# A change to a kernel

A Trainium2 kernel in raw Bass. Each change is traced through the code before it is run; then its result is given, and at the end why.

## The inputs

From the reference program:

~~~python
D_MODEL = 1024
BATCH = 1
SEQ = 256
DEPTH = 1
CHUNK = 64
EPS = 1e-6
ATTN_HEAD_DIM = 64
ATTN_WIDTH = D_MODEL // 2
ATTN_HEADS = ATTN_WIDTH // ATTN_HEAD_DIM
LEFT_CHUNKS = 8
BAND = (LEFT_CHUNKS + 1) * CHUNK
REL_CLIP = 128
N_REL = 2 * REL_CLIP + 1
DN_HEAD_DIM = 128
DN_WIDTH = D_MODEL - ATTN_WIDTH
DN_HEADS = DN_WIDTH // DN_HEAD_DIM
CONV_WIDTH = 4
MIX_WIDTH = ATTN_WIDTH + DN_WIDTH
IN_PROJ_WIDTH = 3 * ATTN_WIDTH + 4 * DN_WIDTH + 2 * DN_HEADS
PEER_HEADS = 8
PEER_KEY_DIM = 256
PEER_HALF = PEER_KEY_DIM // 2
N_KEYS = 128
N_EXPERTS = N_KEYS * N_KEYS
PEER_TOPK = 16
PEER_BLOCK = 128
HG_HEADS = 8
HG_DK = 128
HG_DV = 128
HG_KEY_WIDTH = HG_HEADS * HG_DK
HG_WIDTH = HG_HEADS * HG_DV
SB_HEADS = 16
SB_DH = 64
SB_WIDTH = SB_HEADS * SB_DH
SB_BLOCK = 128
FF_HIDDEN = (8 * D_MODEL + 3 * 256 - 1) // (3 * 256) * 256
IN_SPLITS = (HG_KEY_WIDTH, HG_KEY_WIDTH, HG_WIDTH, HG_WIDTH, SB_WIDTH, SB_WIDTH, SB_WIDTH, D_MODEL, D_MODEL)
IN_WIDTH = sum(IN_SPLITS)
def setup_inputs(seed=0):
    out = dict(first_inputs(seed))
    for name, value in second_inputs(seed + 1).items():
        if name != "x":
            out[name + "_2"] = value
    return out
def setup_inputs(seed=0):
    import zlib
    import numpy as np
    out = dict(_drawn_inputs(seed))
    spreads = {}
    factors = {'norm1_gain': 5.356,
     'attn_q_gain': 8.0,
     'attn_k_gain': 8.0,
     'attn_out_gain': 23.629,
     'dn_a_log': 3.118,
     'dn_out_gain': 7.685,
     'norm2_gain': 10.959,
     'peer_query_gain': 13.057,
     'norm1_gain_2': 3.928,
     'hg_out_norm_2': 107.8,
     'sb_q_norm_2': 40.235,
     'sb_k_norm_2': 36.854,
     'norm2_gain_2': 14.806}
    for name, (base, spread) in spreads.items():
        noise = np.random.default_rng([zlib.crc32(name.encode()), seed]).standard_normal(out[name].shape)
        drawn = base * np.exp(spread * noise) if base else spread * noise
        out[name] = jnp.asarray(drawn.astype(out[name].dtype))
    for name, factor in factors.items():
        out[name] = (out[name] * factor).astype(out[name].dtype)
    return out
~~~

## The kernel

This version passes the check below. Parts that the changes do not touch are left out, as marked.

~~~python
from contextlib import ExitStack
import concourse.bass as bass
from concourse import mybir
F32 = mybir.dt.float32
F32R = mybir.dt.float32r
U32 = mybir.dt.uint32
ALU = mybir.AluOpType
ACT = mybir.ActivationFunctionType
AX = mybir.AxisListType.X
P = 128
D = 1024
KT = D // P
S = 256
TT = S // P
# ... lines 15 to 21 left out
O_CONST = 0
O_GATE2 = 1536
O_X_HI = O_GATE2 + D
O_X_LO = O_X_HI + KT * S
# ... lines 26 to 37 left out
    def add(self, count, source, cols, turned=False):
# ... lines 39 to 80 left out
    def __init__(self, eng, sem, done=0):
        self.eng, self.sem, self.done = eng, sem, done
# ... lines 83 to 94 left out
def build(nc, A, out):
    with ExitStack() as ctx:
        lead = ctx.enter_context(nc.sbuf_tensor("lead", [P, O_R], F32))
        mem = ctx.enter_context(nc.sbuf_tensor("mem", [P, WORDS - O_R], F32))
        mem_base = nc.sbuf_base - 4 * WORDS
        ps = ctx.enter_context(nc.psum_tensor("ps", [P, 8, 512], F32))
        psf = ps[:, :, :].rearrange("p b n -> p (b n)")
# ... lines 102 to 109 left out
        def sem(name):
            stage_sems.append(nc.alloc_semaphore(name))
            return stage_sems[-1]
# ... lines 113 to 116 left out
        def at(off, *shape):
            n = 1
            for s in shape:
                n *= s
            v = lead[:, off:off + n] if off < O_R else mem[:, off - O_R:off - O_R + n]
            if len(shape) == 2:
                v = v.rearrange("p (a b) -> p a b", b=shape[1])
            elif len(shape) == 3:
                v = v.rearrange("p (a b c) -> p a b c", b=shape[1], c=shape[2])
            return v
        def wide(ap, n):
            return ap.unsqueeze(2).to_broadcast([ap.shape[0], ap.shape[1], n])
        ident = at(O_CONST, P)
        ones = at(O_CONST + 128, P)
        anti = at(O_CONST + 256, P)
        upper = at(O_CONST + 384, P)
        strict_low = at(O_CONST + 512, P)
# ... lines 134 to 137 left out
        eps = at(O_CONST + 1152, 1)
        tiny = at(O_CONST + 1160, 160)
# ... lines 140 to 269 left out
        def transposes(pe, pairs):
            for o, i in pairs:
                last = pe.transpose(o, i, ident[0:i.shape[0], 0:i.shape[0]])
            return last
# ... lines 274 to 278 left out
        def turned_hi(act, s_t, s_hi, b0=0, o_hi=O_X_HI):
            for q in range(4):
                act.wait_ge(s_t, b0 + q + 1)
                act.copy(atr(o_hi, KT * S)[:, q * 512:(q + 1) * 512], ps[:, b0 + q, :]).then_inc(s_hi, 1)
# ... lines 283 to 288 left out
        O_MODS = O_R + TT * D
        O_S = O_MODS + 6 * D
# ... lines 291 to 300 left out
        O_CV = O_BA + 96
        LEAD = 3
        conv_in = at(O_CV, 12, S + LEAD)
        O_A = O_CV + 12 * (S + LEAD) + 4
        conv = at(O_S, 12, S)
        O_B = O_A + TT * D
# ... lines 307 to 310 left out
        FILLS = len(fill_at)
        fill_tiles = [at(o, D) for o in fill_at]
        order = [KT, KT + 1] + list(range(KT)) + list(range(KT + 2, 3 * KT))
        PE_SUMS = (2, KT + 2)
        TAIL_SUMS = 21
        late_tiles = [at(O_R + (4 + i) * D, D) for i in range(KT)]
        gate_row = at(O_P1 + N_P1 + 512, 512)
        gate_bias = at(O_P1 + N_P1, 512)
        s_fill = [lasting_sem(f"fill_loaded{i}") for i in range(FILLS)]
        gate_turned = at(O_R + 4 * D, P)[0:KT]
        s_mod = lasting_sem("mod_tile_done")
        def load_fills(sp, first, last):
            for p in range(first, last):
                if p >= FILLS:
                    sp.wait_ge(s_mod, p - FILLS + 1)
                j, half = divmod(2 * ADA + order[p], 2)
                sp.dma_start(fill_tiles[p % FILLS], A["w_ada"][j][:, half * D:(half + 1) * D])\
                    .then_inc(s_fill[p % FILLS], 16)
        def fill_mods(dve, first, last):
            for p in range(first, last):
                dve.wait_ge(s_fill[p % FILLS], 16 * (p // FILLS + 1))
# ... lines 332 to 339 stand in the diff
                    mm = pe.matmul(ps[h * 64:(h + 1) * 64, 7, :], c_wide[:, k, :],
                                   fill_tiles[p % FILLS][:, h * 512:(h + 1) * 512], start=k == 0, stop=k == KT - 1)
                mm.then_inc(s_mod, 1)
        def load_late(sp, i):
            sp.dma_start(late_tiles[i], A["w_ada"][(5 * KT + i) // 2][:, i % 2 * D:(i % 2 + 1) * D]).then_inc(s_late, 16)
        def late_mod(dve, i):
# ... lines 346 to 348 left out
            dve.scalar_tensor_tensor(out=v, in0=v, scalar=1.0, in1=c_row, op0=ALU.mult, op1=ALU.mult,
                                     accum_out=mod_cols[:, 5 * KT + i:5 * KT + i + 1]).then_inc(s_mod, 1)
# ... lines 351 to 353 left out
        def load_gate(eng, row):
            eng.wait_ge(s_grow, 16)
            eng.dma_start(row, gate_rows.to_broadcast([P, D])).then_inc(s_grow, 16)
        def norm_roots(act, rows, src, s_sq, s_src=None):
            for tt in range(TT):
                if s_src is not None:
                    act.wait_ge(s_src, tt + 1)
                act.activation(rows[:, tt, :], src[:, tt, :], ACT.Square, accum_out=tiny[:, tt:tt + 1]).then_inc(s_sq, 1)
# ... lines 362 to 365 left out
        class Norm:
            def __init__(self, tag, rows, src, scale, shift=None, full=None, bank0=4):
                self.bank0 = bank0
                self.rows, self.src, self.scale, self.shift, self.full = rows, src, scale, shift, full
                (self.s_inv, self.s_h, self.s_t, self.s_full, self.s_hi, self.s_lo) = (sem(f"{tag}_{n}") for n in (
                    "inverse", "rows", "transposed", "full", "hi", "lo"))
            def inverse(self, dve):
                dve.reciprocal(tiny[:, 4:6], tiny[:, 2:4]).then_inc(self.s_inv, 1)
                dve.wait_ge(self.s_inv, 1)
                dve.tensor_scalar(self.rows[:, 0, :], self.src[:, 0, :], tiny[:, 4:5], None, ALU.mult).then_inc(self.s_h, 1)
            def other_row(self, act):
                act.wait_ge(self.s_inv, 1)
                act.activation(self.rows[:, 1, :], self.src[:, 1, :], ACT.Identity, scale=tiny[:, 5:6]).then_inc(self.s_h, 1)
# ... lines 379 to 383 left out
            def hi(self, act, q):
                act.wait_ge(self.s_t, q + 1)
                for k in (2 * q, 2 * q + 1):
                    act.activation(x_hi[:, k, :], self.bank(k), ACT.Identity, scale=self.scale[:, k:k + 1],
                                   bias=0.0 if self.shift is None else self.shift[:, k:k + 1]).then_inc(self.s_hi, 1)
# ... lines 389 to 406 left out
        class FirstNorm(Norm):
            def __init__(self, tag, rows, src, scale, shift, full, turned, first):
                super().__init__(tag, rows, src, scale, shift, full)
                self.turned, self.first = turned, first
                self.s_out, self.s_col = sem(f"{tag}_turned_out"), sem(f"{tag}_columns")
# ... lines 412 to 416 left out
            def columns(self, act, k):
                act.wait_ge(mod_used, 2 * k + 2)
                act.activation(self.shift[:, k:k + 1], mod_cols[:, k:k + 1], ACT.Identity, bias=mod_bias[:, k:k + 1])
                act.activation(self.scale[:, k:k + 1], mod_cols[:, KT + k:KT + k + 1], ACT.Identity,
                               scale=gain_cols[:, 0, k:k + 1], bias=self.first[:, k:k + 1]).then_inc(self.s_col, 1)
            def parts(self, act, k):
                act.wait_ge(self.s_out, k // 2 + 1)
                act.wait_ge(self.s_col, k + 1)
                for o, s in ((x_hi, self.s_hi), (self.full, self.s_full)):
                    act.activation(o[:, k, :], self.turned[:, k, :], ACT.Identity, scale=self.scale[:, k:k + 1],
                                   bias=self.shift[:, k:k + 1]).then_inc(s, 1)
# ... lines 428 to 432 left out
        class Turn:
            def __init__(self, tag, rows):
                self.rows = rows
                self.s_t, self.s_hi, self.s_lo = (sem(f"{tag}_{n}") for n in ("transposed", "hi", "lo"))
# ... lines 437 to 457 left out
        HA, DA = 8, 64
        mix = at(O_A, TT, D)
        qkT = at(O_B, HA, S)
        prob = at(O_B + 4096, HA, 384)
        probT = at(O_B + 4096 + 3072, 3 * HA, P)
        O_BT = O_B + 4096 + 6144
        bias_r = at(O_BT, HA, 2 * P)
        qk_gain = at(O_CONST + 1520, 2)
        att_gain = at(O_BT + 2048 + 128, 512)
# ... lines 467 to 482 left out
        heads = lambda tt, first: p1[:, tt, first * DA:(first + HA) * DA].rearrange("p (h d) -> p h d", d=DA)
        with nc.Block() as block:
# ... lines 485 to 568 left out
            def add_tap(dve, step, j, i):
                if i == 1:
                    dve.wait_ge(s_tap0, 2 * j + 2)
                for t in range(4 * j, 4 * j + 4):
                    one = dve.scalar_tensor_tensor(out=conv[:, t, :], in0=conv_in[:, t, i:i + S],
                                                   scalar=taps[:, i * 12 + t:i * 12 + t + 1], in1=conv[:, t, :],
                                                   op0=ALU.mult, op1=ALU.add)
                step(one)
# ... lines 577 to 584 left out
            def _(dve):
                def mods(k):
                    dve.wait_ge(landed[n_ada[k] % SLOTS], st.landed_value(n_ada[k]))
                    for i in range(2):
                        v = st.words(n_ada[k], i * D, D)
                        dve.scalar_tensor_tensor(out=v, in0=v, scalar=1.0, in1=c_row, op0=ALU.mult, op1=ALU.mult,
                                                 accum_out=mod_cols[:, i * KT + k:i * KT + k + 1]).then_inc(mod_used, 1)
# ... lines 592 to 663 left out
            def _(act):
# ... lines 665 to 670 left out
                act.activation(c_row, c_row, ACT.Silu).then_inc(s_csil, 1)
# ... lines 672 to 684 left out
                act.copy(ba_hi, w_ba).then_inc(s_bah, 1)
                def empty(b, c):
                    act.copy(*out_of(b, c)).then_inc(s_bank_a, 1)
# ... lines 688 to 695 left out
                def square(tt, first):
# ... lines 697 to 699 left out
                    act.activation(squares[:, tt, cols], p1[:, tt, cols], ACT.Square).then_inc(s_sq, 1)
# ... lines 701 to 758 left out
        HD = 4
        U = TT * HD
        HP = P // 2
        ends = ((slice(0, HP), slice(0, HP)), (slice(HP, P), slice(HP, P)))
        lev = at(O_P1, 6, P)
        unit_blocks = at(O_P1 + 6 * P, 1, HP)
        s_lv, s_upper = sem("dn_level_steps"), sem("dn_upper_decay")
        O_H = O_MODS
        zsil = p1[:, :, 3 * 512:4 * 512]
        dn_par = at(O_X_LO + 1024, 16)
        dn_gain = at(O_X_LO + 1040, P)
        gb = at(O_X_LO + 1184, 12, U)
        g_, beta_, gc_, eg_, egk_, tmp_, beg_ = (gb[:, i, :] for i in range(7))
        ab = ba.rearrange("p t (b h) -> p t b h", b=2)
        by_tile = lambda v: v.rearrange("p (t h) -> p t h", h=HD)
        g_wide = at(O_B + 2048, U, P)
        Dm, DT, gcB = (at(O_CV + i * 1024, U, P) for i in range(3))
        qk_roots = at(O_H, 2, 4 * S)
# ... lines 777 to 787 stand in the diff
        with nc.Block() as block:
            @block.sync
# ... lines 790 to 797 stand in the diff
                level_masks(pool, lev, 6, s_lv, False)
                for rows, cols in ends:
                    pool.tensor_copy(unit_blocks[rows, 0, :], ident[rows, cols])
                pool.tensor_copy(lev[HP:P, :, 0:HP], lev[HP:P, :, HP:P])
            @block.vector
            def _(dve):
                step = Steps(dve, s_dv)
                vstep = Steps(dve, s_vtap)
                for b in range(0, 4, 2):
# ... lines 807 to 818 stand in the diff
                    dve.wait_ge(s_sc, half + 1)
                    for i, v in enumerate((ps[:, b0 + 2, :].rearrange("p (h t) -> p h t", t=P),
                                           ps[:, b0:b0 + 2, :].rearrange("p b (h t) -> p h b t", t=S))):
                        o = tiny[:, 96 + i * 8 + half * 4:100 + i * 8 + half * 4]
                        one = dve.tensor_reduce(o.rearrange("p (h b) -> p h b", b=2) if i else o, v, AX, ALU.max)
# ... lines 824 to 830 stand in the diff
                        .then_inc(s_ptv, 1)
                dve.wait_ge(s_gl, 1)
                step(dve.scalar_tensor_tensor(out=tmp_, in0=gc_, scalar=0.0, in1=tmp_, op0=ALU.max, op1=ALU.add))
                step(dve.scalar_tensor_tensor(out=by_tile(g_), in0=by_tile(tmp_), scalar=-1.0,
                                              in1=dn_par[:, 8:12].unsqueeze(1).to_broadcast([P, TT, HD]),
                                              op0=ALU.mult, op1=ALU.mult))
                step(dve.tensor_scalar(g_, g_, -110.0, None, ALU.max))
                dve.tensor_copy(g_wide, wide(g_, P)).then_inc(s_g, 1)
                dve.wait_ge(s_ge, 3)
                step(dve.tensor_scalar(beta_, beta_, 1.0, None, ALU.add))
# ... lines 841 to 864 stand in the diff
                    act.wait_ge(s_tr, b + 1)
                    act.activation(qkT[:, 2 * b:2 * b + 2, :], ps[:, turn_bank[b], :].rearrange("p (a t) -> p a t", t=S),
                                   ACT.Identity, scale=qk_gain[:, 1:2]).then_inc(s_ev_a, 1)
                act.activation(conv[:, 0:8, :], conv[:, 0:8, :], ACT.Silu).then_inc(s_silu, 1)
# ... lines 869 to 875 stand in the diff
                    act.wait_ge(s_diff, half + 1)
                    for hd in range(half * 4, half * 4 + 4):
                        b0, n = score_bank[half], hd % 4
                        for i, (a, b, v) in enumerate(((0, P, ps[:, b0 + 2, n * P:(n + 1) * P]),
                                                       (P, 384, ps[:, b0 + n % 2, n // 2 * S:(n // 2 + 1) * S]))):
                            n = i * 8 + hd
                            one = act.activation(prob[:, hd, a:b], v, ACT.Exp, bias=tiny[:, 96 + n:97 + n],
                                                 accum_out=tiny[:, 112 + n:113 + n])
                    one.then_inc(s_exp, 1)
                    if half == 0:
                        act.wait_ge(s_silu, 1)
                        act.activation(at(O_H, 8 * S), conv[:, 0:8, :].rearrange("p a t -> p (a t)"), ACT.Square).then_inc(s_sq, 1)
                act.wait_ge(s_ge, 1)
# ... lines 889 to 905 stand in the diff
                    b0, n = score_bank[hd // 4], hd % 4
                    return ps[:, b0 + 2, n * P:(n + 1) * P], ps[:, b0 + n % 2, n // 2 * S:(n // 2 + 1) * S]
                def biases(hd):
                    b0, b1 = bias_r[:, hd, 0:P], bias_r[:, hd, P:2 * P]
# ... lines 910 to 913 left out
                def products(half):
# ... lines 915 to 925 left out
                        product(n, True)
                    pe.wait_ge(s_even, half + 1)
                    product(1, False)
# ... lines 929 to 935 stand in the diff
                                     p1[:, tt, (b % 2 * 4 + b // 2 * 2 + j) * P:(b % 2 * 4 + b // 2 * 2 + j + 1) * P])
                                    for j in range(2) for tt in range(TT)]).then_inc(s_tr, 1)
                for hd in range(4):
                    biases(hd)
                pe.wait_ge(s_ev_v, 1)
                pe.wait_ge(s_ev_a, 1)
                products(0)
                pe.wait_ge(s_ev_v, 2)
                pe.wait_ge(s_ev_a, 2)
                for hd in range(4, 8):
                    biases(hd)
# ... lines 947 to 964 stand in the diff
                            mm = pe.matmul(o, probT[:, 3 * hd + tt + j, :],
                                           p1[:, j, 2 * 512 + hd * DA:2 * 512 + (hd + 1) * DA],
                                           start=j == 0, stop=j == tt)
# ... lines 968 to 977 stand in the diff
        TI_all = at(O_C + 3 * 1024, U, P)
        XC, XL = (at(O_C + 4 * 1024 + i * 512, U, HP) for i in range(2))
        L, LOW = (at(O_C + 5 * 1024 + i * 512, U, HP) for i in range(2))
        AT = at(O_C + 6 * 1024, U, P)
        vnew = at(O_C + 7 * 1024, U, P)
        wT = at(O_X_LO, HD, P)
        kdec = at(O_X_LO + 512, HD, P)
# ... lines 985 to 988 left out
        (s_zero, s_gbias, s_gexp, s_diff, s_dexp, s_beg, s_tk, s_kk, s_L, s_dv) = (sem("dn_" + n) for n in (
            "inverse_cleared", "gate_bias_loaded", "gate_exps", "differences", "decays", "beta_decay",
            "k_transposed", "grams", "lower", "steps"))
        with nc.Block() as block:
            @block.sync
            def _(sp):
                for h in range(2):
# ... lines 996 to 1002 stand in the diff
                pool.wait_ge(s_zero, 1)
                pool.wait_ge(s_dexp, 2)
                pool.affine_select(out=DT, in_=DT, compare_op=ALU.is_ge, fill=0.0, base=0, pattern=[[0, U], [1, P]],
                                   channel_multiplier=-1).then_inc(s_upper, 1)
            @block.scalar
            def _(act):
                act.activation(eg_, gc_, ACT.Exp).then_inc(s_gexp, 1)
                act.activation(qgT, gcB[:, HD:U, :], ACT.Exp).then_inc(s_gexp, 1)
                act.wait_ge(s_diff, 2)
                act.activation(Dm, Dm, ACT.Exp).then_inc(s_dexp, 1)
                act.activation(DT, DT, ACT.Exp).then_inc(s_dexp, 1)
                act.activation(egk_[:, 0:HD], egk_[:, 0:HD], ACT.Exp).then_inc(s_gexp, 1)
                act.wait_ge(s_tk, 1)
                act.wait_ge(s_beg, 1)
                kt = psf[:, 2048:3072].rearrange("p (u t) -> p u t", t=P)
                for u in range(U):
                    act.activation(kbg[:, u, :], kt[:, u, :], ACT.Identity, scale=beg_[:, u:u + 1])
# ... lines 1020 to 1028 stand in the diff
                step(dve.tensor_tensor(Dm, wide(gc_, P), gcB, ALU.subtract))
                dve.tensor_scalar(DT, Dm, -1.0, 0.0, ALU.mult, ALU.min).then_inc(s_diff, 1)
                dve.wait_ge(s_diff, 1)
                dve.tensor_tensor(egk_[:, 0:HD], gcB[:, 0:HD, P - 1], gc_[:, 0:HD], ALU.subtract)
# ... lines 1033 to 1052 stand in the diff
                for b in range(2):
                    for u in range(U):
# ... lines 1055 to 1064 stand in the diff
            return v[:, 4 * a:4 * a + 4, :].rearrange("p u t -> p (u t)")
        s_osq2 = sem("delta_out_squares")
        s_vt, s_vb, s_gb = (sem(n) for n in ("dn_v_turned", "dn_v_scaled", "gate1_spread"))
        s_C, s_xp, s_xe, s_y, s_T, s_gz, s_diag = (sem("inv_" + n) for n in (
            "level_part", "x_product", "x_copied", "update_product", "updated", "gain_gate", "diagonal_set"))
        (s_u, s_ue, s_uT, s_w, s_wT, s_st, s_ste, s_wS, s_vn, s_o, s_oe, s_std, s_dv) = (sem("delta_" + n) for n in (
            "u", "u0_copied", "u1_copied", "w", "w_copied", "state", "state_copied", "w_state", "v_new", "out",
            "out_sums", "out_std", "steps"))
        with nc.Block() as block:
# ... lines 1074 to 1077 left out
            def _(pool):
                for i in range(6):
                    if i == 4:
                        pool.wait_ge(s_T, 2)
                    elif i > 4:
# ... lines 1083 to 1088 stand in the diff
                one.then_inc(s_gz, 1)
            @block.tensor
            def _(pe):
                def blocks(bank, u, left, right):
                    for rows, _ in ends:
# ... lines 1094 to 1101 stand in the diff
                        mm = blocks(4 + a, u, Cm[0][:, u, :], unit_blocks[:, 0, :])
                    mm.then_inc(s_y, 1)
                for i in range(1, 6):
                    pe.wait_ge(s_C, i + 1)
                    for a in range(2):
                        pe.wait_ge(s_T, 2 * (i - 1) + a + 1)
                        for u in range(4 * a, 4 * a + 4):
                            mm = blocks(a, u, Cm[i % 4][:, u, :], TI[:, u, :])
                        mm.then_inc(s_xp, 1)
                    for a in range(2):
                        pe.wait_ge(s_xe, 2 * (i - 1) + a + 1)
                        for u in range(4 * a, 4 * a + 4):
# ... lines 1114 to 1119 stand in the diff
                mm.then_inc(s_xp, 1)
                pe.wait_ge(s_xe, 11)
                for u in range(U):
                    mm = pe.matmul(ps[0:HP, 2, u * HP:(u + 1) * HP], T[0:HP, u, :], XL[0:HP, u, :], start=True, stop=True)
# ... lines 1124 to 1139 left out
                mm.then_inc(s_o, 1)
# ... lines 1141 to 1150 left out
                mm.then_inc(s_o, 1)
                pe.wait_ge(s_uT, 1)
                pe.wait_ge(s_gbias, 32)
                for h in range(2):
                    pe.matmul(ps[:, h, :], ones[h * 64:h * 64 + 1, :], gate_row[h * 64:h * 64 + 1, :], start=True, stop=False)
                for h in range(2):
                    mm = pe.matmul(ps[:, h, :], ones[h * 64:h * 64 + 1, :], gate_bias[h * 64:h * 64 + 1, :], start=False, stop=True)
# ... lines 1158 to 1172 stand in the diff
                act.wait_ge(s_xp, 11)
                act.copy(XL[0:HP, :, :], ps[0:HP, 0, :].rearrange("p (u t) -> p u t", t=HP)).then_inc(s_xe, 1)
                for rows, cols in ends:
                    act.copy(TI_all[rows, :, cols], TI[rows, :, :]).then_inc(s_diag, 1)
                act.wait_ge(s_w, 1)
                act.copy(wT, ps[:, 2, :].rearrange("p (u t) -> p u t", t=P)).then_inc(s_wT, 1)
                act.wait_ge(s_st, 1)
                act.copy(state, ps[:, 3, :].rearrange("p (u t) -> p u t", t=P)).then_inc(s_ste, 1)
                load_roots(act)
                for tt in range(TT):
                    act.wait_ge(s_oe, tt + 1)
                    for u in range(4 * tt, 4 * tt + 4):
                        one = act.activation(at(O_C + u * P, P), mix[:, tt, 512 + u % 4 * P:512 + (u % 4 + 1) * P], ACT.Square,
                                             accum_out=tiny[:, u:u + 1])
                    one.then_inc(s_osq2, 1)
                    act.wait_ge(s_osq2, tt + 1)
                    act.activation(tiny[:, 8 + 4 * tt:12 + 4 * tt], tiny[:, 4 * tt:4 * tt + 4], ACT.Sqrt, bias=eps,
                                   scale=1.0 / P).then_inc(s_std, 1)
# ... lines 1191 to 1194 left out
            def _(dve):
                step = Steps(dve, s_dv)
                for i in range(6):
                    for a in range(2):
                        dve.wait_ge(s_y, 2 * i + a + 1)
                        if i:
                            dve.wait_ge(s_T, 2 * i)
                        v = half_columns(flat_half(T, a), i, 0)
                        w = half_columns(flat_half(Cm[0], a) if i == 0 else ps[:, 2 + a, 0:256], i, 0)
                        dve.tensor_tensor(v, v, w, ALU.subtract)
# ... lines 1205 to 1210 stand in the diff
                                  ALU.mult).then_inc(s_T, 1)
                fill_mods(dve, PE_SUMS[1] + 7, PE_SUMS[1] + 9)
                dve.wait_ge(s_u, 1)
                dve.tensor_copy(vnew[:, 0:HD, :], ps[:, 0, :].rearrange("p (u t) -> p u t", t=P)).then_inc(s_ue, 1)
                dve.tensor_copy(vnew[:, HD:U, :], ps[:, 1, :].rearrange("p (u t) -> p u t", t=P)).then_inc(s_uT, 1)
# ... lines 1216 to 1218 left out
                dve.wait_ge(s_o, 1)
# ... lines 1220 to 1224 left out
                for tt in range(TT):
                    if tt:
                        dve.wait_ge(s_o, 2)
# ... lines 1228 to 1234 left out
        def rows_stage(tag, seg, chunks, upto, left, dve_part, turn=None, act_after=None, first=None, last=None, beside=None):
            s_steps, s_rows = sem(f"{tag}_steps"), sem(f"{tag}_rows_done")
# ... lines 1237 to 1293 left out
        def product_rows(tt, j=0):
            return psf[:, j * 2048 + tt * D:j * 2048 + (tt + 1) * D]
        O_TMP = O_C
        s_xsum, s_xsq = sem("x1_rows"), sem("x1_squares")
# ... lines 1298 to 1303 left out
        s_cols = sem("mods_added")
        def mods_beside_rows(dve, i):
            if i in (5, 7, 9):
                fill_mods(dve, TAIL_SUMS + (i - 5) // 2, TAIL_SUMS + (i - 3) // 2)
            elif i == 12:
                cols = mod_cols[:, 3 * KT:5 * KT]
                dve.wait_ge(s_mod, 3 * KT)
# ... lines 1311 to 1321 left out
        NH, KD, NK, TOP = 8, 256, 128, 16
# ... lines 1323 to 1344 left out
        (s_ld, s_qa, s_qv, s_sq, s_std, s_qn, s_kt, s_kto, s_t, s_tv, s_ta, s_sc, s_scv, s_sca, s_dv) = (
            sem("query_" + n) for n in (
                "params", "rows_act", "rows_dve", "squares", "std", "normed", "keys_transposed", "keysT", "transposed",
                "qT_dve", "qT_act", "scores", "scores_dve", "scores_act", "steps"))
        norm2 = Norm("norm2", h, x, norm_scale, norm_shift, at(O_P1, KT, S))
        with nc.Block() as block:
# ... lines 1351 to 1394 left out
            def _(dve):
                step = Steps(dve, s_dv)
                def scale(c):
# ... lines 1398 to 1424 left out
            def _(act):
                def roots(c):
                    act.wait_ge(s_qa, c + 1)
                    act.wait_ge(s_qv, c + 1)
                    for i in range(4):
                        tt, hd, n = i // 2, 2 * c + i % 2, 4 * c + i
                        act.activation(at(O_Q - 4096 + n * KD, KD), qrows[:, tt, hd * KD:(hd + 1) * KD], ACT.Square,
                                       accum_out=tiny[:, n:n + 1]).then_inc(s_sq, 1)
                    act.wait_ge(s_sq, 4 * c + 4)
                    act.activation(tiny[:, 32 + 4 * c:36 + 4 * c], tiny[:, 4 * c:4 * c + 4], ACT.Sqrt, bias=eps,
                                   scale=1.0 / KD).then_inc(s_std, 1)
# ... lines 1436 to 1459 left out
        (s_G, s_st, s_route, s_dv, s_e, s_gn, s_t, s_pt, s_o1, s_o2, s_gm, s_ge) = (sem("experts_" + n) for n in (
            "gelu", "acts_stored", "routed", "steps", "exp", "normed", "picks_transposed", "picksT", "onehot1",
            "onehot2", "gate_product", "gate_out"))
# ... lines 1463 to 1771 left out
        (s_bank_v, s_bank_a, s_par, s_lv, s_lt, s_lm, s_le, s_sg, s_f, s_kx, s_ln, s_scan, s_zero) = (
            sem("proj2_" + n) for n in (
                "bank_out_dve", "bank_out_act", "params", "level_steps", "logits_transposed", "logits_shifted",
                "logits_exp", "sigmoids", "forget", "inputs", "log_forget", "cumulated", "scores_zero"))
        s_lb = sem("proj2_logits_out")
        (s_d, s_e, s_z, s_m, s_p, s_dv, s_cross, s_o, s_oc, s_osq, s_ostd, s_oinv, s_gate) = (
            sem("hgrn_" + n) for n in (
                "exponents", "exps", "scaled", "level_product", "level_taken", "steps", "cross_copied", "out", "out_copied",
                "out_squares", "out_std", "out_inverse", "out_gate"))
# ... lines 1781 to 1786 left out
        with nc.Block() as block:
# ... lines 1788 to 1802 left out
            def _(pe):
# ... lines 1804 to 1892 left out
                def heads(j):
# ... lines 1894 to 1977 left out
            def _(dve):
# ... lines 1979 to 2025 left out
                def scale(i, part):
# ... lines 2027 to 2197 left out
            def _(act):
# ... lines 2199 to 2221 left out
                def out_squares():
                    act.wait_ge(s_oc, 2)
                    act.wait_ge(s_sum, 4)
                    for i in range(2 * HH):
                        tt, hd = divmod(i, HH)
                        one = act.activation(at(O_L + 128 + NB + i * P, P), p2[:, tt, hd * P:(hd + 1) * P], ACT.Square,
                                             accum_out=tiny[:, i:i + 1])
# ... lines 2229 to 2231 left out
                def take_qk(j):
                    for b in (1, 3):
                        act.wait_ge(s_tr, 4 * j + b + 1)
                        v = ps[0:SD, 4 + b, :].rearrange("p (a t) -> p a t", t=S)
                        if b == 1:
                            act.wait_ge(s_col, 1)
                            for a in range(2):
                                one = act.activation(qkT[j % 2][:, 2 + a, :], v[:, a, :], ACT.Identity,
                                                     scale=qk_col[:, 2, 4 * j + 2 + a:4 * j + 3 + a])
# ... lines 2241 to 2465 left out
    arrays, A = {}, {}
# ... lines 2467 to 2483 left out
        A[name] = nc.dram_tensor(f"in_{name}", a.shape, mybir.dt.from_np(a.dtype), kind="ExternalInput").ap()
# ... lines 2485 to 2488 left out
~~~

## The check

Each version is built for the chip and then run in the instruction-level simulator with its race detector on. The run must end, and the outputs must be finite and agree with the reference within bounds. A version can fail by a data race, a semaphore race, a deadlock, NaN or inf, wrong values, a read of memory that it has not written, or a refusal by the build. The simulator fills memory that was never written with NaN and refuses most reads of bytes that still belong to an earlier tile. The race detector takes semaphore waits and drains, with what follows from them, as order. Queue order serves between TensorE's matmuls and transposes, except in the row-tile case below; on another engine it does not order a compute instruction's write after an earlier compute instruction's read, whatever the distance. It also counts as data races, when nothing orders them, two engines on one PSUM bank and 32-partition quadrant, reads included; two matmuls from different row tiles of one tiling mode into one bank and quadrant; and two Pool instructions in which different Q7 cores both read or both write the same 16 partitions, the cores being counted from each operand's start partition. A wait on an engine's compute instruction covers its earlier compute instructions. Most reads of SBUF or PSUM bytes last written under another tensor's name are refused, padding included.

## Change 1, to the kernel above

~~~diff
--- before.py
+++ after.py
@@ -332,8 +332,9 @@
                 v = fill_tiles[p % FILLS]
                 dve.scalar_tensor_tensor(out=v, in0=v, scalar=1.0, in1=c_row, op0=ALU.mult, op1=ALU.mult,
                                          accum_out=mod_cols[:, 2 * ADA + order[p]:2 * ADA + order[p] + 1]).then_inc(s_mod, 1)
-        def gate_sums(pe):
-            for p in range(*PE_SUMS):
+        def gate_sums(pe, first, last):
+            pe.wait_ge(s_mod, PE_SUMS[0])
+            for p in range(first, last):
                 k = order[p]
                 pe.wait_ge(s_fill[p % FILLS], 16 * (p // FILLS + 1))
                 for h in range(2):
@@ -777,11 +778,13 @@
         score_bank = (3, 0)
         turn_bank = (0, 1, 2, 6)
         prob_bank = (3, 4, 5, 0, 1, 2)
+        s_gain_dn, s_fit = sem("dn_gain_loaded"), sem("dn_decay_fit")
+        fit = at(O_B + 512 + 4 * 1024, U, P)
         s_par_dn, s_silu, s_sq, s_ssum = (sem("dn_" + n) for n in ("params", "silu", "squares", "norms"))
-        s_tr, s_ev_v, s_ev_a, s_sc, s_diff, s_exp, s_pt, s_ptv, s_o, s_on, s_osq, s_ostd, s_dv = (
+        s_tr, s_ev_v, s_ev_a, s_sc, s_diff, s_exp, s_pt, s_ptv, s_o, s_osq, s_ostd, s_dv = (
             sem("att_" + n) for n in (
                 "qk_transposed", "qkT_dve", "qkT_act", "scores", "shifted", "exp",
-                "probs_transposed", "probT_dve", "heads", "out_rows", "out_squares", "out_std", "steps"))
+                "probs_transposed", "probT_dve", "heads", "out_squares", "out_std", "steps"))
         s_vtap, s_even = sem("dn_v_conv_steps"), sem("att_even_scores")
         s_gpre, s_ge, s_gl, s_g, s_gcm, s_ln, s_root = (sem("dn_" + n) for n in (
             "gate_sum", "gate_exp", "gate_ln", "gate", "cumulated", "norm_ln", "norm_roots"))
@@ -790,8 +793,8 @@
             def _(sp):
                 sp.dma_start(dn_par[:, 0:4], A["dn_a_log"].to_broadcast([P, 4])).then_inc(s_par_dn, 16)
                 sp.dma_start(dn_par[:, 4:8], A["dn_dt_bias"].to_broadcast([P, 4])).then_inc(s_par_dn, 16)
-                sp.dma_start(dn_gain, A["dn_out_gain"].to_broadcast([P, P])).then_inc(s_par_dn, 16)
-                load_fills(sp, FILLS - 1, PE_SUMS[0] + FILLS)
+                sp.dma_start(dn_gain, A["dn_out_gain"].to_broadcast([P, P])).then_inc(s_gain_dn, 16)
+                load_fills(sp, FILLS - 1, PE_SUMS[0] + FILLS + 1)
             @block.gpsimd
             def _(pool):
                 pool.wait_ge(s_tr, 4)
@@ -807,12 +810,11 @@
                     dve.wait_ge(s_tr, b + 1)
                     dve.tensor_scalar(qkT[:, 2 * b:2 * b + 2, :], ps[:, turn_bank[b], :].rearrange("p (a t) -> p a t", t=S),
                                       qk_gain[:, 0:1], None, ALU.mult).then_inc(s_ev_v, 1)
-                dve.wait_ge(s_par_dn, 48)
+                add_tap(dve, vstep, 2, 1)
+                dve.wait_ge(s_par_dn, 32)
                 step(dve.tensor_tensor(by_tile(gc_), ab[:, :, 1, :], dn_par[:, 4:8].unsqueeze(1).to_broadcast([P, TT, HD]), ALU.add))
                 step(dve.tensor_scalar(tmp_, gc_, -1.0, None, ALU.mult))
                 dve.tensor_tensor(tmp_, tmp_, gc_, ALU.max).then_inc(s_gpre, 1)
-                add_tap(dve, vstep, 2, 1)
-                fill_mods(dve, 0, PE_SUMS[0])
                 for half in range(2):
                     hs = slice(half * 4, half * 4 + 4)
                     b0 = score_bank[half]
@@ -824,7 +826,10 @@
                     step(one)
                     less = tiny[:, 96:112].rearrange("p (i h) -> p i h", i=2)[:, :, hs]
                     dve.tensor_scalar(less, less, -1.0, None, ALU.mult).then_inc(s_diff, 1)
-                    add_tap(dve, vstep, 2, 2 + half)
+                    if half == 0:
+                        fill_mods(dve, 0, PE_SUMS[0])
+                    else:
+                        add_tap(dve, vstep, 2, 2)
                 for b in range(6):
                     dve.wait_ge(s_pt, b + 1)
                     dve.tensor_copy(probT[:, 4 * b:4 * b + 4, :], ps[:, prob_bank[b], :].rearrange("p (a t) -> p a t", t=P))\
@@ -841,24 +846,20 @@
                 step(dve.reciprocal(beta_, beta_))
                 dve.wait_ge(s_exp, 2)
                 step(dve.reciprocal(tiny[:, 112:128], tiny[:, 112:128]))
-                dve.wait_ge(s_o, 1)
-                for tt in range(TT):
-                    dve.tensor_tensor(mix[:, tt, 0:512].rearrange("p (h d) -> p h d", d=DA),
-                                      ps[:, 3 + tt, :].rearrange("p (h d) -> p h d", d=DA),
-                                      wide(tiny[:, 112 + 8 * tt:120 + 8 * tt], DA), ALU.mult).then_inc(s_on, 1)
+                dve.tensor_tensor(fit, strict_low.unsqueeze(1).to_broadcast([P, U, P]), wide(beta_, P), ALU.mult).then_inc(s_fit, 1)
+                add_tap(dve, vstep, 2, 3)
                 for i in range(2):
                     v = conv[:, 4 * i:4 * i + 4, :].rearrange("p a t -> p (a t)")
                     dve.wait_ge(s_root, i + 1)
                     dve.scalar_tensor_tensor(out=v, in0=v, scalar=1.0 if i else P ** -0.5, in1=qk_roots[:, i, :],
                                              op0=ALU.mult, op1=ALU.mult)
+                dve.wait_ge(s_o, 1)
+                for tt in range(TT):
+                    dve.tensor_tensor(mix[:, tt, 0:512].rearrange("p (h d) -> p h d", d=DA),
+                                      ps[:, 3 + tt, :].rearrange("p (h d) -> p h d", d=DA),
+                                      wide(tiny[:, 112 + 8 * tt:120 + 8 * tt], DA), ALU.mult)
                 dve.wait_ge(s_gcm, 1)
-                dve.tensor_copy(gcB, psf[:, 2560:3584].rearrange("p (u t) -> p u t", t=P))
-                dve.tensor_copy(gc_, ps[:, 7, 0:U])
-                dve.wait_ge(s_ostd, 1)
-                step(dve.reciprocal(tiny[:, 4:6], tiny[:, 2:4]))
-                for tt in range(TT):
-                    dve.scalar_tensor_tensor(out=mix[:, tt, 0:512], in0=mix[:, tt, 0:512], scalar=tiny[:, 4 + tt:5 + tt],
-                                             in1=att_gain, op0=ALU.mult, op1=ALU.mult)
+                dve.tensor_copy(gc_, ps[:, 2, 0:U])
             @block.scalar
             def _(act):
                 for b in range(1, 4, 2):
@@ -869,7 +870,7 @@
                 act.activation(zsil, zsil, ACT.Silu)
                 act.wait_ge(s_gpre, 1)
                 act.activation(tmp_, tmp_, ACT.Exp, scale=-1.0).then_inc(s_ge, 1)
-                act.wait_ge(s_par_dn, 48)
+                act.wait_ge(s_par_dn, 32)
                 act.activation(dn_par[:, 8:12], dn_par[:, 0:4], ACT.Exp).then_inc(s_ge, 1)
                 act.activation(by_tile(beta_), ab[:, :, 0, :], ACT.Exp, scale=-1.0).then_inc(s_ge, 1)
                 for half in range(2):
@@ -889,17 +890,13 @@
                 act.activation(tmp_, tmp_, ACT.Ln, bias=1.0).then_inc(s_gl, 1)
                 for i in range(2):
                     act.wait_ge(s_ssum, i + 1)
-                    act.activation(qk_roots[:, i, :], psf[:, 3072:4096], ACT.Ln, bias=eps).then_inc(s_ln, 1)
+                    act.activation(qk_roots[:, i, :], psf[:, 2560:3584], ACT.Ln, bias=eps).then_inc(s_ln, 1)
                 for i in range(2):
                     act.wait_ge(s_ln, i + 1)
                     act.activation(qk_roots[:, i, :], qk_roots[:, i, :], ACT.Exp, scale=-0.5).then_inc(s_root, 1)
-                act.wait_ge(s_on, 2)
-                act.wait_ge(s_pt, 6)
-                for tt in range(TT):
-                    act.activation(prob[:, 0:4, 0:P], mix[:, tt, 0:512].rearrange("p (a t) -> p a t", t=P), ACT.Square,
-                                   accum_out=tiny[:, tt:tt + 1]).then_inc(s_osq, 1)
-                    act.wait_ge(s_osq, tt + 1)
-                act.activation(tiny[:, 2:4], tiny[:, 0:2], ACT.Sqrt, bias=eps, scale=1.0 / 512).then_inc(s_ostd, 1)
+                act.wait_ge(s_vtap, 3)
+                act.wait_ge(s_gcm, 1)
+                act.copy(gcB, psf[:, 2560:3584].rearrange("p (u t) -> p u t", t=P))
             @block.tensor
             def _(pe):
                 def places(hd):
@@ -929,7 +926,7 @@
                     product(3, False).then_inc(s_sc, 1)
                 def square_sums(i):
                     for h in range(2):
-                        mm = pe.matmul(ps[:, 6 + h, :], ones, at(O_H, 4, 512)[:, 2 * i + h, :], start=True, stop=True)
+                        mm = pe.matmul(ps[:, 5 + h, :], ones, at(O_H, 4, 512)[:, 2 * i + h, :], start=True, stop=True)
                     mm.then_inc(s_ssum, 1)
                 for b in range(4):
                     transposes(pe, [(ps[:, turn_bank[b], j * S + tt * P:j * S + (tt + 1) * P],
@@ -947,18 +944,19 @@
                 products(1)
                 for b in range(6):
                     if b == 3:
+                        gate_sums(pe, PE_SUMS[0], PE_SUMS[0] + 2)
+                        pe.wait_ge(s_ptv, 3)
                         pe.wait_ge(s_sq, 1)
                         square_sums(0)
                     pe.wait_ge(s_exp, 2 if b >= 3 else 1)
                     transposes(pe, [(ps[:, prob_bank[b], j * P:(j + 1) * P],
                                      prob[:, (4 * b + j) // 3, (4 * b + j) % 3 * P:(4 * b + j) % 3 * P + P])
                                     for j in range(4)]).then_inc(s_pt, 1)
+                pe.wait_ge(s_ln, 1)
+                square_sums(1)
                 for hd in range(HA):
                     if hd % 4 == 0:
                         pe.wait_ge(s_ptv, 6 if hd else 3)
-                    if hd == 4:
-                        pe.wait_ge(s_ln, 1)
-                        square_sums(1)
                     for tt in range(TT):
                         o = ps[:, 3 + tt, hd * DA:(hd + 1) * DA]
                         for j in range(tt + 1):
@@ -968,10 +966,11 @@
                 mm.then_inc(s_o, 1)
                 pe.wait_ge(s_g, 1)
                 pe.wait_ge(s_ln, 2)
-                pe.matmul(ps[:, 7, 0:U], upper, g_, start=True, stop=True)
+                pe.matmul(ps[:, 2, 0:U], upper, g_, start=True, stop=True)
                 for u in range(U):
                     mm = pe.matmul(psf[:, 2560 + u * P:2560 + (u + 1) * P], g_wide[:, u, :], upper, start=True, stop=True)
                 mm.then_inc(s_gcm, 1)
+                gate_sums(pe, PE_SUMS[0] + 2, PE_SUMS[0] + 3)
         O_C = O_B + 512
         kbg, vb = (at(O_C + i * 1024, U, P) for i in range(2))
         T, TI = (at(O_C + 2 * 1024 + i * 512, U, HP) for i in range(2))
@@ -996,7 +995,7 @@
                     sp.dma_start(gate_bias[h * 64:h * 64 + 1, :].rearrange("o (k p) -> o k p", p=P),
                                  A["b_ada"][:, 2 * KT + 4 * h:2 * KT + 4 * h + 4].rearrange("p (o k) -> o k p", o=1))\
                         .then_inc(s_gbias, 16)
-                load_fills(sp, PE_SUMS[0] + FILLS, PE_SUMS[1] + FILLS)
+                load_fills(sp, PE_SUMS[0] + FILLS + 1, PE_SUMS[1] + FILLS)
             @block.gpsimd
             def _(pool):
                 pool.memset(TI_all[HP:P, :, 0:HP], 0.0).then_inc(s_zero, 1)
@@ -1020,9 +1019,6 @@
                 act.wait_ge(s_gexp, 3)
                 for u in range(HD):
                     act.activation(kdec[:, u, :], kt[:, u, :], ACT.Identity, scale=egk_[:, u:u + 1])
-                act.activation(conv[:, 8:12, :], conv[:, 8:12, :], ACT.Silu)
-                act.wait_ge(s_mod, PE_SUMS[1])
-                act.copy(gate_row, ps[:, 7, :])
             @block.vector
             def _(dve):
                 step = Steps(dve, s_dv)
@@ -1033,20 +1029,20 @@
                 dve.tensor_scalar(Dm, Dm, 0.0, None, ALU.min).then_inc(s_diff, 1)
                 dve.wait_ge(s_gexp, 1)
                 dve.tensor_tensor(beg_, beta_, eg_, ALU.mult).then_inc(s_beg, 1)
+                dve.wait_ge(s_zero, 1)
+                dve.tensor_copy(T, unit_blocks.to_broadcast([P, U, HP]))
+                dve.tensor_copy(TI, unit_blocks.to_broadcast([P, U, HP]))
                 dve.wait_ge(s_dexp, 1)
-                step(dve.tensor_tensor(Dm, Dm, strict_low.unsqueeze(1).to_broadcast([P, U, P]), ALU.mult))
-                step(dve.tensor_tensor(Dm, Dm, wide(beta_, P), ALU.mult))
+                step(dve.tensor_tensor(Dm, Dm, fit, ALU.mult))
                 dve.wait_ge(s_kk, 1)
                 gram = psf[:, 0:1024].rearrange("p (u t) -> p u t", t=P)
                 for rows, cols in ends:
                     dve.tensor_tensor(L[rows, :, :], gram[rows, :, cols], Dm[rows, :, cols], ALU.mult)
                 dve.tensor_tensor(LOW[HP:P, :, :], gram[HP:P, :, 0:HP], Dm[HP:P, :, 0:HP], ALU.mult).then_inc(s_L, 1)
-                dve.wait_ge(s_zero, 1)
-                dve.tensor_copy(T, unit_blocks.to_broadcast([P, U, HP]))
-                dve.tensor_copy(TI, unit_blocks.to_broadcast([P, U, HP]))
                 dve.wait_ge(s_gexp, 2)
                 step(dve.tensor_tensor(qgT, qgT, conv[:, 0:4, P:S], ALU.mult))
                 dve.wait_ge(s_upper, 1)
+                dve.wait_ge(s_kk, 2)
                 dve.tensor_tensor(AT, psf[:, 1024:2048].rearrange("p (u t) -> p u t", t=P), DT, ALU.mult).then_inc(s_L, 1)
             @block.tensor
             def _(pe):
@@ -1055,10 +1051,12 @@
                         c, hd = divmod(u, HD)
                         q, k = conv[:, hd, c * P:(c + 1) * P], conv[:, 4 + hd, c * P:(c + 1) * P]
                         mm = pe.matmul(psf[:, b * 1024 + u * P:b * 1024 + (u + 1) * P], k, (k, q)[b], start=True, stop=True)
-                mm.then_inc(s_kk, 1)
-                transposes(pe, [(psf[:, 2048 + u * P:2048 + (u + 1) * P], conv[:, 4 + u % HD, u // HD * P:(u // HD + 1) * P])
-                                for u in range(U)]).then_inc(s_tk, 1)
-                gate_sums(pe)
+                    mm.then_inc(s_kk, 1)
+                    if b == 0:
+                        transposes(pe, [(psf[:, 2048 + u * P:2048 + (u + 1) * P],
+                                         conv[:, 4 + u % HD, u // HD * P:(u // HD + 1) * P]) for u in range(U)])\
+                            .then_inc(s_tk, 1)
+                gate_sums(pe, PE_SUMS[0] + 3, PE_SUMS[1])
         def half_columns(v, i, which):
             return v.rearrange("p (n two s) -> p n two s", two=2, s=1 << i)[:, :, which, :]
         def flat_half(v, a):
@@ -1083,6 +1081,7 @@
                         pool.wait_ge(s_xp, 2 * (i - 4))
                     pool.tensor_tensor(Cm[i % 4], L, lev[:, i:i + 1, 0:HP].to_broadcast([P, U, HP]), ALU.mult)\
                         .then_inc(s_C, 1)
+                pool.wait_ge(s_gain_dn, 16)
                 for tt in range(TT):
                     z3 = zsil[:, tt, :].rearrange("p (h d) -> p h d", d=P)
                     one = pool.tensor_tensor(z3, z3, dn_gain.unsqueeze(1).to_broadcast([P, HD, P]), ALU.mult)
@@ -1094,8 +1093,6 @@
                         mm = pe.matmul(ps[rows, bank, u % 4 * HP:(u % 4 + 1) * HP], left[rows, :], right[rows, :],
                                        start=True, stop=True)
                     return mm
-                transposes(pe, [(psf[:, 3072 + u * P:3072 + (u + 1) * P], conv[:, 8 + u % HD, u // HD * P:(u // HD + 1) * P])
-                                for u in range(U)]).then_inc(s_vt, 1)
                 for a in range(2):
                     pe.wait_ge(s_C, 1)
                     for u in range(4 * a, 4 * a + 4):
@@ -1114,6 +1111,10 @@
                             blocks(2 + a, u, XC[:, u, :], T[:, u, :])
                             mm = blocks(4 + a, u, T[:, u, :], XC[:, u, :])
                         mm.then_inc(s_y, 1)
+                    if i == 1:
+                        pe.wait_ge(s_silu, 3)
+                        transposes(pe, [(psf[:, 3072 + u * P:3072 + (u + 1) * P],
+                                         conv[:, 8 + u % HD, u // HD * P:(u // HD + 1) * P]) for u in range(U)]).then_inc(s_vt, 1)
                 pe.wait_ge(s_T, 12)
                 for u in range(U):
                     mm = pe.matmul(ps[0:HP, 0, u * HP:(u + 1) * HP], LOW[HP:P, u, :], TI[HP:P, u, :], start=True, stop=True)
@@ -1158,15 +1159,23 @@
                 mm.then_inc(s_gb, 1)
             @block.scalar
             def _(act):
+                act.activation(conv[:, 8:12, :], conv[:, 8:12, :], ACT.Silu).then_inc(s_silu, 1)
+                act.copy(gate_row, ps[:, 7, :]).then_inc(s_silu, 1)
                 for i in range(1, 6):
                     for a in range(2):
                         act.wait_ge(s_xp, 2 * (i - 1) + a + 1)
                         if i > 1:
                             act.wait_ge(s_y, 2 * (i - 1) + a + 1)
                         act.copy(XC[:, 4 * a:4 * a + 4, :], ps[:, a, 0:256].rearrange("p (u t) -> p u t", t=HP)).then_inc(s_xe, 1)
-                    if i < 5:
+                    if i == 1:
+                        for tt in range(TT):
+                            act.activation(at(O_C + 8 * 1024 + 128, 512), mix[:, tt, 0:512], ACT.Square,
+                                           accum_out=tiny[:, 128 + tt:129 + tt]).then_inc(s_osq, 1)
+                            act.wait_ge(s_osq, tt + 1)
+                        act.activation(tiny[:, 130:132], tiny[:, 128:130], ACT.Sqrt, bias=eps, scale=1.0 / 512).then_inc(s_ostd, 1)
+                    else:
                         act.wait_ge(s_vt, 1)
-                        for u in (2 * i - 2, 2 * i - 1):
+                        for u in (2 * i - 4, 2 * i - 3):
                             one = act.activation(vb[:, u, :], psf[:, 3072 + u * P:3072 + (u + 1) * P], ACT.Identity,
                                                  scale=beta_[:, u:u + 1])
                         one.then_inc(s_vb, 1)
@@ -1205,6 +1214,13 @@
                         v = half_columns(flat_half(TI, a), i, 1)
                         dve.tensor_tensor(v, v, half_columns(ps[:, 4 + a, 0:256], i, 1), ALU.subtract).then_inc(s_T, 1)
                     fill_mods(dve, PE_SUMS[1] + i, PE_SUMS[1] + i + 1)
+                    if i == 2:
+                        dve.wait_ge(s_ostd, 1)
+                        step(dve.reciprocal(tiny[:, 132:134], tiny[:, 130:132]))
+                    if i in (3, 4):
+                        v = mix[:, i - 3, 0:512]
+                        dve.scalar_tensor_tensor(out=v, in0=v, scalar=tiny[:, 129 + i:130 + i], in1=att_gain,
+                                                 op0=ALU.mult, op1=ALU.mult)
                 fill_mods(dve, PE_SUMS[1] + 6, PE_SUMS[1] + 7)
                 dve.wait_ge(s_y, 13)
                 dve.tensor_scalar(TI_all[0:HP, :, HP:P], ps[0:HP, 2, :].rearrange("p (u t) -> p u t", t=HP), -1.0, None,
~~~

### Trace

1. Hunks in order.
- `gate_sums` takes `first, last` and waits `s_mod` 2: bank 7, `fill_tiles`, `s_fill`.
- New `s_gain_dn`, `s_fit`; `fit` at O_B+4608, 1024 words; `s_on` dropped.
- SP: `dn_gain` signals `s_gain_dn`; fills go one further.
- Attention DVE: tap 1 first, wait 32, `fill_mods` in half 0, tap 2 in half 1, then `fit`, tap 3, `mix` later; `gcB` and the norm leave; `gc_` from bank 2.
- Attention ACT: wait 32, Ln from banks 5-6, squares replaced by the `gcB` copy.
- Attention PE: `square_sums` in banks 5-6, gate sums split, cumulated gate in bank 2.
- Decay block: `fit` product, earlier `T`/`TI`, `s_kk` twice; Silu and `gate_row` copy leave; fills resume at FILLS+3.
- Inverse block: Pool waits `s_gain_dn`; v transposes move to i==1; ACT gets Silu, `gate_row`, `mix` squares; DVE gets the norm.

2. Fill counts. `order` is [8, 9, 0..7, ...], so p=2..9 gives k=0..7. PE does p=2,3 at b==3, p=4 at the end, p=5..9 in the next block: all eight once, `start` at k=0, `stop` at k=7. SP loads FILLS-1, FILLS, FILLS+1, FILLS+2 with waits none (if p<FILLS), 1, 2, 3. Value 3 comes from PE's p=2 in the same block. The next range starts at FILLS+3, wait 4, and PE's p=3,4 have already given 4 and 5. The last, p=FILLS+9, waits 10, from p=9. No gap.

3. Can different increments meet an `s_mod` wait? DVE increments for p=0,1 and PE for p=2 on. `pe.wait_ge(s_mod, PE_SUMS[0])` precedes PE's first increment, so values 1 and 2 are DVE's and 3..10 PE's. The inverse block's DVE increments come after the block change. Closed.

4. Does anything start a group in bank 7 between p=2 and p=9? Turn banks are 0,1,2,6; score banks 3,4,5 and 0,1,2; probability banks 3,4,5,0,1,2; heads 3,4; `square_sums` `5 + h`; cumulated columns 2560..3583 are banks 5,6; `upper` product bank 2. In the decay block grams are banks 0-3 and k transposes 4-5. Bank 7 stays alone. h=0 covers quadrants 0-1 and h=1 quadrants 2-3, so each `start` clears only its own bits. `c_wide` is not written in attention or decay code as printed, so it predates both.

5. Bank 5 and 6 reuse. `square_sums(0)` overwrites bank 5, last holding probability transposes b=2; DVE's copy is `s_ptv` 3, and `pe.wait_ge(s_ptv, 3)` is there. ACT's score reads of bank 5 end with `s_exp` 1, waited at b=0. Bank 6 was turn bank b=3, read by ACT with `s_ev_a` 2, waited. `square_sums(1)` follows `s_ln` 1, the cumulated products `s_ln` 2. Ln i=0 overwrites square rows 0,1 after `s_ssum` 1, which read exactly those.

6. Bank 2: b=5 writes it and DVE takes it with `s_ptv` 6, waited at hd==4. Then `upper` writes, `s_gcm` follows on a later matmul, and DVE reads. ACT reads banks 5,6 under the same wait. No two engines share a bank there.

7. Cycle question in attention. PE at b==3 needs `s_mod` 2. DVE reaches `fill_mods` after `s_diff` 1, which needs `s_sc` 1, issued earlier by PE. `s_ptv` 3 needs `s_pt` 3 and DVE past half 1, needing `s_sc` 2, also earlier. ACT's exps need `s_gpre`, now after tap 1; its `s_tap0` 6 has no increment in this block's printed engines, so it comes from before, and tap 1 waits on nothing of ACT's here. DVE's `s_gl`, `s_ge` 3, `s_exp` 2 need ACT only up to Ln of `tmp_`. ACT's `s_vtap` 3 needs DVE's third tap, which precedes its `s_root` waits. DVE's `s_o` needs only `s_ptv` 6 and the square sums; `s_g` is given earlier. No cycle.

8. `fit` covers O_B+4608..5632, inside `prob` (O_B+4096..7168). Can it clobber probabilities? DVE has passed `s_pt` 6 in the six-copy loop, so every PE read of `prob` is over, and `s_exp` 2 covers ACT's writes. `beta_` is final through `step`. Then XC/XL use those words, first in the inverse block. `T`, `TI` (O_C+2048..3072) and `TI_all` (O_C+3072..4096) stop short of O_C+4096. Product strict_low·beta·Dm is the old one regrouped.

9. `gcB` is O_CV+2048..3072; `conv_in` tile 8 starts at 2072. Would ACT overwrite inputs of tap 3? `act.wait_ge(s_vtap, 3)` waits for the third tap, each tap giving one step. Taps 1, 2, 3 are all issued once, each after the former's step. Tile 7's tail (to 2072) was read by taps of the earlier block.

10. Parameters: `s_par_dn` gets 16+16, both waits are 32. `dn_gain` is read only by Pool in the inverse block, behind `s_gain_dn` 16.

11. Decay block. `s_kk` 1 follows b=0's eight matmuls (banks 0,1), 2 follows b=1's (banks 2,3). DVE reads columns 0..1023 after 1 and 1024..2047 after 2. `T`/`TI` need `unit_blocks`, from the attention Pool, and lie over old `g_wide` words, whose PE reads lie before the block change. Reliance on the block change as order is borne out by unsignalled `conv` writes crossing it.

12. Inverse block. `s_silu`: 1 from attention, 2 after Silu of conv 8:12, 3 after the `gate_row` copy of bank 7. PE waits 3 before transposing into banks 6,7. That protects both conv and bank 7, and also gives PE the later `gate_row` read. All gate sums ended in the preceding block. DVE and Pool leave banks 6,7 alone in the inversion loop.

13. vb: i=2..5 give u=(0,1),(2,3),(4,5),(6,7), four `s_vb` increments as before. `s_vt` is given after PE's i==1 products, which need ACT's `s_xe` 1,2 only, before ACT's first `s_vt` wait at i=2. No cycle.

14. Norm: ACT accumulates to tiny 128,129, waits `s_osq` 1,2, Sqrt to 130,131. DVE at i==2 waits `s_ostd`, reciprocal to 132,133 with `step`; i=3 uses 132 and `mix` row 0, i=4 uses 133 and row 1. `tiny` has 160 columns. The overwrite of `mix` follows ACT's reads through `s_ostd`.

15. The ACT scratch O_C+8320..8832 lies past `vnew` (ends O_C+8192) and before `att_gain` (O_C+11904). Neighbours `Cm`, `qgT`, `state` are defined in left-out lines, so overlap with them, or of them with `att_gain`, cannot be tested; no printed line shows one. Removed `s_on` has no printed waiter.

16. Nothing found fails. The riskiest new access is the v transposes into bank 7 beside the gate sum, closed by `pe.wait_ge(s_silu, 3)`; next is `fit` over `prob`, closed by the `s_pt` waits. The remaining doubt is unseen placement around the scratch. The forecast is a pass.

Verdict before the run: it passes the check (chance of passing: 85 in 100).

### Result

The version passed the check. It also gave the right result on a Trainium2 chip.

## Why change 1 passed

A near version failed with a data race:

~~~text
RaceCondition: Single-core race (core 0)
WRITE(mem) without proper synchronization with prior op READ(mem) which is DVE instruction #163, but this WRITE is only synchronized with DVE instructions through #158.
Prior Instruction I-1451 : DVE TensorScalarPtr out=[dt.float32@mem_set+10240:[[37248, 128], [1, 256]]] in=[dt.float32@mem_set+17531:[[37248, 128], [1, 256]], dt.float32@lead_set+1516:[[18944, 128], [1, 1]], dt.float32@mem_set+10240:[[37248, 128], [1, 256]]] op0=AluOpType.mult reverse0=False op1=AluOpType.add reverse1=False apply_transpose=False is_tensor_scalar_addr=False is_scalar_tensor_tensor=True is_tensor_tensor_scan=False negate_second_output=False 
[cut]
~~~

From that version to this one:

~~~diff
--- before.py
+++ after.py
@@ -895,4 +895,5 @@
                     act.wait_ge(s_ln, i + 1)
                     act.activation(qk_roots[:, i, :], qk_roots[:, i, :], ACT.Exp, scale=-0.5).then_inc(s_root, 1)
+                act.wait_ge(s_vtap, 3)
                 act.wait_ge(s_gcm, 1)
                 act.copy(gcB, psf[:, 2560:3584].rearrange("p (u t) -> p u t", t=P))
~~~

The tightest place is the moved copy `act.copy(gcB, ...)`. `gcB` covers O_CV+2048 to O_CV+3072, and `conv_in` tile 8 starts at O_CV+2072, so the copy overwrites inputs of the value taps. Before the change DVE made this copy; now ACT makes it, and tap 3 has moved to a late place on DVE. `act.wait_ge(s_vtap, 3)` puts the copy after that tap.

The near version lacks only this line. Its prior read is a DVE multiply-add with output at mem+10240, which is `conv[:, 8, :]` (8192 + 8*256), and input at mem+17531. That fits tap 3 of tile 8 if O_CV is at mem+15456; `gcB` would then be 17504 to 18528. The message cuts off the writer, so the ACT copy is likely.

Without the line, the copy's latest order after DVE runs through `s_gcm`, which PE gives after `s_g`. After the `g_wide` copy DVE issues the `beta_` add, two reciprocals, `fit`, then the first multiply-add of tap 3: five on, which fits #158 and #163. `s_root` carries no order from DVE's tap to ACT. The check's statement of the race detector's rules decides: only waits and drains, with what follows from them, order two engines. The version also ran right on a chip.

The trace in hindsight. The forecast was right. Step 9 decided it: it found the overlap from 2072 and closed it with `act.wait_ge(s_vtap, 3)`, though step 16 ranked the v transposes and `fit` as riskier. Step 7, "DVE's `s_o` needs only `s_ptv` 6 and the square sums", is false: before the heads PE also waits for `s_mod` 2, `s_fill`, `s_sq` 1, `s_exp` 2 and ACT's `s_ln` 1; no cycle follows. Step 11, "`T`/`TI` ... lie over old `g_wide` words", is false for `TI`: `g_wide` ends at O_B+3072, where `TI` starts; only `T` overlaps it. The step counting of `Steps` and the scratch's neighbours in step 15 rested on left-out lines; the pass settles both for this check.

To carry over. When a copy moves to another engine and its destination overlays inputs of work that has also moved, find that work's last read and check that the new engine waits on a semaphore raised at or after it; a wait reached through a third engine may cover only earlier instructions.
